# A change to a kernel

A Trainium2 kernel in raw Bass. Each change is traced through the code before it is run; then its result is given, and at the end why.

## The inputs

From the reference program:

~~~python
D_MODEL = 1024
BATCH = 1
SEQ = 512
DEPTH = 2
GRID_W = 64
Q_BLOCK = 128
ROPE_THETA = 10000.0
EPS = 1e-6
GQA_HEADS = 8
GQA_KV_HEADS = 2
GQA_GROUP = GQA_HEADS // GQA_KV_HEADS
GQA_HEAD_DIM = 64
GQA_WIDTH = GQA_HEADS * GQA_HEAD_DIM
GQA_KV_WIDTH = GQA_KV_HEADS * GQA_HEAD_DIM
MLA_HEADS = 8
MLA_Q_RANK = 256
MLA_KV_RANK = 128
MLA_NOPE_DIM = 64
MLA_ROPE_DIM = 32
MLA_V_DIM = 64
MLA_QK_DIM = MLA_NOPE_DIM + MLA_ROPE_DIM
MLA_WIDTH = MLA_HEADS * MLA_V_DIM
MIX_WIDTH = GQA_WIDTH + MLA_WIDTH
IN_SIZES = (GQA_WIDTH, GQA_KV_WIDTH, GQA_KV_WIDTH, MLA_Q_RANK, MLA_KV_RANK + MLA_ROPE_DIM)
IN_WIDTH = sum(IN_SIZES)
IN_OFFSETS = tuple(int(v) for v in np.cumsum(IN_SIZES)[:-1])
MEM_TOKENS = 256
MEM_HEADS = 4
MEM_HEAD_DIM = 128
MEM_WIDTH = MEM_HEADS * MEM_HEAD_DIM
N_EXPERTS = 16
EXPERT_FF = 512
EC_CAPACITY_FACTOR = 2
CTX_LEN = 256
N_GROUPS = 4
GROUP_W = D_MODEL // N_GROUPS
HEAD_DIM = 64
N_HEADS = GROUP_W // HEAD_DIM
NA_WIN_ROWS = 8
NA_WIN_COLS = 16
def setup_inputs(seed=0):
    out = dict(first_inputs(seed))
    for name, value in second_inputs(seed + 1).items():
        if name != "x":
            out[name + "_2"] = value
    return out
def setup_inputs(seed=0):
    import zlib
    import numpy as np
    out = dict(_drawn_inputs(seed))
    spreads = {}
    factors = {'gqa_q_norm': 3.982,
     'gqa_k_norm': 3.686,
     'mla_q_norm': 3.524,
     'out_norm_gqa': 2.927,
     'out_norm_mla': 3.155,
     'ln_mem': 8.0,
     'ln_mem_kv': 8.0,
     'ln_ffn': 3.695,
     'ln_final': 2.809,
     'norm1_g_2': 7.996,
     'norm2_g_2': 4.569,
     'na_rpb_2': 41.251,
     'sgu_ln_g_2': 8.0,
     'sgu_ln_b_2': 8.0,
     'sgu_b_2': 8.0,
     'diff_lq1_2': 8.0,
     'diff_lk1_2': 8.0,
     'diff_lq2_2': 8.0,
     'diff_lk2_2': 8.0,
     'diff_subln_g_2': 64.0,
     'final_g_2': 9.061}
    for name, (base, spread) in spreads.items():
        noise = np.random.default_rng([zlib.crc32(name.encode()), seed]).standard_normal(out[name].shape)
        drawn = base * np.exp(spread * noise) if base else spread * noise
        out[name] = __import__('jax').numpy.asarray(drawn.astype(out[name].dtype))
    for name, factor in factors.items():
        out[name] = (out[name] * factor).astype(out[name].dtype)
    return out
~~~

## The kernel

This version passes the check below. Parts that the changes do not touch are left out, as marked.

~~~python
import math
from contextlib import ExitStack
import numpy as np
import concourse.bass as bass
from concourse import mybir
from concourse.alu_op_type import AluOpType as ALU
F32 = mybir.dt.float32
F32R = mybir.dt.float32r
ACT = mybir.ActivationFunctionType
AX = mybir.AxisListType.X
ADD, MUL, SUB, MAX = ALU.add, ALU.mult, ALU.subtract, ALU.max
P = 128
D = 1024
KD = D // P
T = 512
TB = T // P
CT = 256
L = 2
EPS = 1e-6
# ... lines 20 to 22 left out
EXPERTS, CAP, FF = 16, 64, 512
PAIRS = EXPERTS // 2
# ... lines 25 to 29 left out
AHEAD = 3
SLABS = 8
CHUNK = 2048
# ... lines 33 to 58 left out
N2 = _at
# ... lines 60 to 152 left out
def in_blocks(name, a):
    lead, (rows, cols) = a.shape[:-2], a.shape[-2:]
    parts = []
    for (r0, r1), (c0, c1) in CUTS[name]:
# ... lines 157 to 163 stand in the diff
    def __init__(self, known, sems):
        self.known, self.sems, self.at = known, sems, {}
    def put(self, key, value):
        assert key not in self.at, key
        self.at[key] = value
    def after(self, key):
        sem, value = self.known[key] if self.known is not None else ("tensor_step", 1)
        return self.sems[sem], value
class Done:
    def __init__(self, steps, name):
        self.steps, self.name, self.count = steps, name, 0
    def __call__(self, *keys):
        self.count += 1
        for key in keys:
            self.steps.put(key, (self.name, self.count))
        return self.steps.sems[self.name], 1
    def meet(self, name):
        self.steps.put(("meet", name, self.name), (self.name, self.count))
        if self.steps.known is None:
            return []
        others = [self.steps.known["meet", name, o] for o in ENGINES if o != self.name]
        return [(self.steps.sems[o], value) for o, value in others if value > 0]
class Ring:
    def __init__(self, steps, name, slots):
        self.steps, self.name, self.slots, self.n, self.owner, self.former = steps, name, slots, 0, {}, None
    def take(self, key):
        slot = self.n % len(self.slots)
        self.n += 1
        self.former = self.free(self.owner[slot]) if slot in self.owner else None
        self.owner[slot] = key
        self.steps.put(("slot", self.name, key), slot)
        return self.slots[slot]
    def take_pair(self, key):
        self.n += self.n % 2
        slot = self.n % len(self.slots)
        self.n += 2
        formers = [self.free(self.owner[i]) for i in (slot, slot + 1) if i in self.owner]
        self.owner[slot] = self.owner[slot + 1] = key
        self.steps.put(("slot", self.name, key), slot)
        return self.pairs[slot // 2], formers
    def get(self, key):
        known = self.steps.known
        return self.slots[0 if known is None else known[("slot", self.name, key)]]
    def get_pair(self, key):
        known = self.steps.known
        return self.pairs[0 if known is None else known[("slot", self.name, key)] // 2]
    def free(self, key):
        return ("free", self.name, key)
def build(nc, A, known):
    ctx = ExitStack()
    with ctx:
        def sem(name):
            return ctx.enter_context(nc.semaphore(name))
        tensor_step, vector_step, scalar_step, pool_step = (sem(n) for n in ENGINES)
        sems = dict(zip(ENGINES, (tensor_step, vector_step, scalar_step, pool_step)))
        st = Steps(known, sems)
        after = st.after
        NW = 8
        HI_SLOTS = (5, 6, 7)
# ... lines 223 to 229 left out
        def sb(name, n, dtype=F32, stack=ctx):
            return stack.enter_context(nc.sbuf_tensor(name, [P, n], dtype))
# ... lines 232 to 235 left out
        X = sb("x", KD * T)[:, :].rearrange("p (k t) -> p k t", k=KD)
# ... lines 237 to 239 left out
        with ExitStack() as place:
            sb("below_block_high", HI_SLOTS[0] * CHUNK, stack=place)
            HI = sb("block_tokens_high", len(HI_SLOTS) * CHUNK, F32R, place)[:, :].rearrange("p (k t) -> p k t", k=KD)
# ... lines 243 to 252 left out
        def mat(name, k=P, m=P):
            i = MATS.index(name) * P
            return mats[0:k, i:i + m]
# ... lines 256 to 258 left out
        class Carve:
            def __init__(self, at=0):
                self.at = at
            def __call__(self, *dims):
                n = int(np.prod(dims))
                self.at += n
                assert self.at <= ARENA, (self.at, ARENA)
                return self.shaped(arena[:, self.at - n:self.at], dims)
            def shaped(self, a, dims):
                if len(dims) == 2:
                    a = a.rearrange("p (a b) -> p a b", a=dims[0])
                elif len(dims) == 3:
                    a = a.rearrange("p (a b c) -> p a b c", a=dims[0], b=dims[1])
                return a
            def rounded(self, name, *dims):
                at = self.at
                self(*dims)
                return self.shaped(rounded(name, at, self.at - at)[:, :], dims)
            def ring(self, name, n, *dims):
                return Ring(st, name, [self(*dims) for _ in range(n)])
        PB = Ring(st, "PB", banks[0:6])
        PB.pairs = [p[:, :] for p in pairs[0:3]]
        PO = Ring(st, "PO", banks[6:8])
        W = Ring(st, "W", [w[:, :] for w in weights])
# ... lines 283 to 322 left out
        for l in range(L):
            def conditioned(q, a, b):
                if l == 0:
                    for k in range(a, b):
                        ada_chunk(l, q, k)
# ... lines 328 to 337 left out
            conditioned(1, 0, AHEAD)
            if l == 0:
                chunk(("feat", l), fo[:, o:o + 4 * CT + 256], 4 * CT + 256)
            else:
                chunk(("feat", l), fo[:, o + 4 * CT:o + 4 * CT + 256], 256)
# ... lines 343 to 361 stand in the diff
            outs(1)
            outs(3)
            for n, (kind, s, i) in enumerate(ff_chunks()):
# ... lines 365 to 375 left out
        WF = lambda key: ("free", "W", key)
# ... lines 377 to 410 left out
        for n, key in enumerate(load_order):
# ... lines 412 to 431 left out
        used = []
# ... lines 433 to 438 stand in the diff
            return KD - 1 if tag[0] in ("mem", "moe", "fin1", "fin2", "n2x", "n2c") or tag in (("n1x", 1), ("n1c", 1)) else 0
        def paired(c, tag, nk, p_slots, t_slots, spread=None):
            return dict(RB=Ring(st, "RB" + tag, spread) if spread else c.ring("RB" + tag, 1, T), RS=c.ring("RS" + tag, 3, 8), PR=c.ring("PR" + tag, p_slots, nk),
                        PT=[c.ring(f"PT{h}" + tag, n, nk // P, P) for h, n in enumerate(t_slots)], ST=c.ring("ST" + tag, 6, 1))
        def turned(S, u):
            return S["PT"][u[4]] if isinstance(S["PT"], list) else S["PT"]
        B = {}
        for l in range(L):
# ... lines 447 to 463 left out
            b.update(HH=c.rounded(f"mem_tokens_high{l}", KD, T), O=c(4, T), OH=c.rounded(f"mem_out_high{l}", 4, T),
                     OL=Carve(34 * T).rounded(f"mem_out_low{l}", 4, T))
            b.update(common(c, t))
            b.update(paired(c, t, CT, 4, (6,)))
            B["mem", l] = b
# ... lines 469 to 474 stand in the diff
            b["XI"] = c.ring("XI" + t, 2, KD, 2 * P)
            b["OT"] = Ring(st, "OT" + t, [c.rounded(f"one_hot_turned{l}_{i}", T) for i in range(2)])
# ... lines 477 to 483 left out
        c = Carve()
        C = c(KD, CT)
        vec2 = c(N2)
        ADA = [c(48, 2) for _ in range(L)]
# ... lines 488 to 494 stand in the diff
            c = Carve(base2)
            H = c(KD, T + CT)
            Y2 = c(2, T + CT)
            com = common(c, f".b2{l}", 2, 2)
            base3 = c.at
# ... lines 500 to 505 stand in the diff
            c = Carve(base3)
            t = f".sgu{l}"
            B["sgu", l] = dict(U=c(2, T + CT), VS=c(6, 256), XH=Ring(st, "XH" + t, com["SQ"].slots), GS=Ring(st, "GS" + t, com["Y"].slots),
                               BN=c(6, 8), ST=c(8, 8), TM=com["N"], **com)
# ... lines 510 to 535 left out
        def v2(name, l=None, k=0, rows=P, n=1):
            o = V2[name if l is None else (name, l)] + k
            return vec2[0:rows, o:o + n]
# ... lines 539 to 575 left out
        def _(eng):
            done = Done(st, "tensor_step")
            meet = done.meet
            def weight(key):
                assert key in slot_of and key not in used, key
                used.append(key)
                eng.wait_ge(*after(("w", key)))
                return as_dims(weights[slot_of[key]], dims_of[key])
# ... lines 584 to 624 left out
            mm = lambda o, a, b, first=True, last=True: eng.matmul(o, a, b, start=first, stop=last, skip_group_check=True)
            tr = lambda o, a, rows=P: eng.transpose(o, a, mat("ident", rows, rows))
# ... lines 627 to 636 left out
            def norm_sum(tag, S, k, nk, ones, n=T, ring=PO):
                first = summed_first(tag)
                if k < first - 1:
                    return
                if first and k == first - 1:
                    eng.wait_ge(*after(("summed", tag)))
                    ring.take(("ms", tag))
                    if ring.former:
                        eng.wait_ge(*after(ring.former))
                    mm(ring.get(("ms", tag))[:, 0:n], mat(ones), S["AC"].get(tag)[:, 0:n], True, False).then_inc(*done(S["AC"].free(tag)))
                    return
                eng.wait_ge(*after(("sq", tag, k)))
                if k == 0:
                    ring.take(("ms", tag))
# ... lines 651 to 658 stand in the diff
            def turn(u, S, blocks, ready="p"):
                eng.wait_ge(*after((ready, u)))
# ... lines 661 to 726 left out
            for l in range(L):
# ... lines 728 to 790 left out
                        tile(("S", u), [S["QM"].get((l, h))[0:QK, q * P:q * P + P]], [S["KM"].get((l, h))[0:QK, :]],
                             free=(S["QM"].free((l, h)), S["KM"].free((l, h))) if q == TB - 1 else ())
# ... lines 793 to 817 left out
                nxt = ("mem", l)
# ... lines 819 to 854 left out
                    tile(("S", pu + (0,)), [S["QT"][:, j, q * P:q * P + P]], [S["KT"][:, j, :]], n=CT)
# ... lines 856 to 957 left out
                def in_proj(p):
# ... lines 959 to 962 left out
                    for n in ("w_gate", "w_up"):
# ... lines 964 to 966 left out
                        for kh in range(2):
# ... lines 968 to 972 left out
                            i.then_inc(*done(*[WF((n, l, p, kh, hf)) for hf in range(2)], *((("out", (n, l, p)),) if kh else ()), *((S["XI"].free((l, p // 2)),) if kh and n == "w_up" and p % 2 else ())))
                def turn_hidden(p):
                    eng.wait_ge(*after(("hh", l, p)))
# ... lines 976 to 981 left out
                def down(p):
                    eng.wait_ge(*after(("htc", l, p)))
                    h = S["HT"].get((l, p))
                    for ch in range(2):
# ... lines 986 to 992 left out
                        i.then_inc(*done(("out", ("y", l, p, ch)), *[WF(("w_down", l, p, ch, hf)) for hf in range(2)], *((S["HT"].free((l, p)),) if ch else ())))
                def scatter(p):
                    for ch in range(2):
                        eng.wait_ge(*after(("yc", l, p, ch)))
                    eng.wait_ge(*after(("otc", l, p)))
# ... lines 998 to 1005 stand in the diff
                for p in range(PAIRS):
                    in_proj(p)
                    if p + 2 < PAIRS:
                        gather(p // 2 + 1, p % 2)
                    routes(p)
                    if l and p == PAIRS - 1:
                        meet("block2")
                    if p + 2 >= PAIRS:
                        scatter(p - 1)
                    turn_hidden(p)
                    if 0 < p < PAIRS - 2:
# ... lines 1017 to 1044 stand in the diff
                    if n == 1 or l == 0:
                        norm_sum((f"n{n}c", l), S, k, KD, "one1024", CT)
            for l in range(L):
# ... lines 1048 to 1056 stand in the diff
                HX, HC = [[(S["HI"][:, k, cols], S["HT"][:, k, cols]) for k in range(KD)] for cols in (slice(0, T), slice(T, T + CT))]
                def project(key, name, js=range(2), ctx_too=True, w=None, then=(), free=None):
# ... lines 1059 to 1073 left out
                        tile3((key, l, c), [(S["HI"][:, k, c * P:c * P + P], S["HT"][:, k, c * P:c * P + P]) for k in range(KD)],
                              [(w[0][:, k, :], w[1][:, k, :]) for k in range(KD)], 256, free=(WF((name, l)),) if c == nb - 1 else ())
# ... lines 1076 to 1257 left out
                for n, (kind, s, i) in enumerate(ff_chunks()):
# ... lines 1259 to 1265 left out
                    if kind == "ff1" and s == 0:
                        XP, CP = [[(S["HH"][:, k, cols], S["HL"][:, k, cols]) for k in range(KD)] for cols in (slice(0, T), slice(T, T + CT))]
                        ms = range(2 * i, 2 * i + 2)
                        if i == 0:
                            first = wh, wl
# ... lines 1271 to 1302 left out
        def _(eng):
# ... lines 1304 to 1309 left out
                eng.preload_act_table_set("natural_log_exp_and_others")
            def squares(tag, S, srcs, n=T, needs=None):
# ... lines 1312 to 1318 stand in the diff
                    act(s[:, 0:n], a, ACT.Square).then_inc(*done(("sq", tag, k)))
            def root(tag, S, ring=PO, n=T, bias=None):
                eng.wait_ge(*after(("out", ("ms", tag))))
                y = S["Y"].take(tag)[:, 0:n]
                if S["Y"].former:
                    eng.wait_ge(*after(S["Y"].former))
                act(y, ring.get(("ms", tag))[:, 0:n], ACT.Ln, bias=eps() if bias is None else bias).then_inc(*done())
                eng.wait_ge(scalar_step, done.count)
                act(y, y, ACT.Exp, scale=-0.5).then_inc(*done(("y", tag)))
                eng.wait_ge(scalar_step, done.count)
# ... lines 1329 to 1375 left out
            def split_high(key):
                eng.wait_ge(*after(("w", key)))
                if high_former[key]:
                    eng.wait_ge(*after(high_former[key]))
                act(parts_of(key)[0], raw_of(key)).then_inc(*done(("high", key)))
# ... lines 1381 to 1392 left out
            for l in range(L):
# ... lines 1394 to 1544 left out
                for p in range(PAIRS):
# ... lines 1546 to 1559 left out
                        eng.wait_ge(*after(S["HT"].former))
                    copy(h, ("ht", l, p), PB.get(("ht", l, p)).rearrange("p (f s) -> p f s", f=4), ("htc", l, p))
# ... lines 1562 to 1567 stand in the diff
                    if l and p == 4:
                        eng.wait_ge(*after(("vec2",)))
                        act(CE.rearrange("p a b -> p (a b)"), v2("cond", n=16), ACT.Tanh, scale=0.5).then_inc(*done(("ce",)))
                        for i in range(L):
# ... lines 1572 to 1589 stand in the diff
                        act(s, X[:, k, :], ACT.Square, scale=final[:, k:k + 1]).then_inc(*done(("sq", ("n1x", 0), k)))
                else:
                    squares(("mix", 1), S, [X[:, k, :] for k in range(KD)], needs=lambda k: ("x", ("moe", l), k))
            def mod_squares(n, l, S, both):
# ... lines 1594 to 1597 left out
                for k in range(KD):
                    for r in range(1 + both):
# ... lines 1600 to 1605 left out
                        act(s[:, 0:(T, CT)[r]], (X, C)[r][:, k, :], ACT.Square).then_inc(*done(("sq",) + key))
            def mod_shift(n, l, H, both, parts=None, then=None):
                for r in range(2 if both else 1):
                    tag = (f"n{n}{'xc'[r]}", l)
                    cols = slice(0, T) if r == 0 else slice(T, T + CT)
                    for k in range(KD):
                        eng.wait_ge(*after(("h", tag, k)))
                        dst = H if parts is None else parts
# ... lines 1614 to 1637 stand in the diff
                H = S["H"]
# ... lines 1639 to 1658 stand in the diff
                for i, (cols, n) in enumerate(((slice(0, T), T), (slice(T, T + CT), CT))[:1 + both]):
                    for j in range(2):
                        key = ("fa", l, j, "c") if i else ("fa", l, j)
                        copy(S["AT"][:, j, cols], key, PB.get(key)[:, 0:n], ("fac", l, j, i))
                for c in range(nb):
# ... lines 1664 to 1669 stand in the diff
                    for j in js:
                        for i in range(1 + both):
                            cols = (slice(0, T), slice(T, T + CT))[i]
                            eng.wait_ge(*after(("yy", l, g, j, i)))
                            act(S["YH"][g][:, j, cols], S["YG"][:, j, cols]).then_inc(*done(("yh", l, g, j, i)))
                for i in range(1 + both):
                    for j in range(2):
                        key = ("fyc", l, j) if i else ("fy", l, j)
                        eng.wait_ge(*after(("out", key)))
                        act(S["YH"][0][:, j, (slice(0, T), slice(T, T + CT))[i]], PB.get(key)[:, 0:(T, CT)[i]]).then_inc(*done(("yh", l, 0, j, i)))
# ... lines 1680 to 1858 left out
                root(("n2x", l), S)
                if both:
                    root(("n2c", l), S, n=CT)
# ... lines 1862 to 1871 stand in the diff
                        hid = S["HID"].take((l, s))
                        if S["HID"].former:
# ... lines 1874 to 1895 left out
        def _(eng):
            done = Done(st, "vector_step")
            meet = done.meet
            stt = lambda o, a, s, b, p, q: eng.scalar_tensor_tensor(out=o, in0=a, scalar=s, in1=b, op0=p, op1=q)
            tt = eng.tensor_tensor
            ts = eng.tensor_scalar
# ... lines 1902 to 1926 left out
            def rstd(tag, S, ring=PO, n=T, eps=EPS):
                eng.wait_ge(*after(("y", tag)))
                y = S["Y"].get(tag)[:, 0:n]
                newton(y, ring.get(("ms", tag))[:, 0:n], S["N"][:, 0:n], src_free=(ring.free(("ms", tag)),), eps=eps)
                return y
# ... lines 1932 to 1942 left out
                    eng.tensor_reduce(s[:, 0:1], PB.get(("S", u))[:, 0:n], AX, MAX, negate=True).then_inc(*done(("nb", u)))
# ... lines 1944 to 1950 left out
                    eng.tensor_copy(pt[:, 0:blocks, :], PB.get_pair(("T", u))[:, 0:blocks * P].rearrange("p (c q) -> p c q", c=blocks)).then_inc(*done(PB.free(("T", u)), ("pt", u, 0)))
# ... lines 1952 to 1982 left out
            def split_low(key):
                eng.wait_ge(*after(("high", key)))
                high, low = parts_of(key)
                tt(low, raw_of(key), high, SUB).then_inc(*done(("split", key)))
# ... lines 1987 to 1993 left out
            for l in range(L):
# ... lines 1995 to 2149 left out
                ts(S["WB"][E, :], S["WA"][E, :], 0.0, None, ALU.is_lt).then_inc(*done(("sel", l)))
# ... lines 2151 to 2157 left out
                stt(S["POS"], PB.get(key)[:, 0:TB * EXPERTS].rearrange("p (c e) -> p c e", c=TB), 1.0, S["MK"], ADD, MUL).then_inc(*done(PB.free(key)))
                eng.wait_ge(vector_step, done.count)
                ts(S["POS"], S["POS"], -1.0, None, ADD).then_inc(*done())
# ... lines 2161 to 2168 left out
                tt(S["AFP"][:, :, :, 1], S["AF"], S["AFP"][:, :, :, 0], SUB).then_inc(*done(("afp", l)))
                def gates(p):
                    key = ("gt", l, p)
                    eng.wait_ge(*after(("out", key)))
                    for hf in range(2):
                        r = slice(CAP * hf, CAP * hf + CAP)
# ... lines 2175 to 2180 stand in the diff
                        stt(S["YL"][:, cols], PB.get(key), S["GT"][:, p:p + 1], S["YH"][:, cols], MUL, SUB).then_inc(*done(PB.free(key), ("yc", l, p, ch)))
                def combine(p):
                    for k in range(KD):
                        key = ("sc", l, p, k)
                        eng.wait_ge(*after(("out", key)))
# ... lines 2186 to 2206 stand in the diff
                        lam_init = 0.8 - 0.6 * math.exp(-0.3 * i)
                        eng.wait_ge(*after(("lame", i)))
                        tt(s[:, 4:5], s[:, 3:4], s[:, 2:3], SUB).then_inc(*done())
                        eng.wait_ge(vector_step, done.count)
                        ts(s[:, 4:5], s[:, 4:5], -lam_init, None, ADD).then_inc(*done())
                        eng.wait_ge(vector_step, done.count)
                        ts(s[:, 5:6], v2("subln", i), 1.0 - lam_init, None, MUL).then_inc(*done())
                        eng.wait_ge(vector_step, done.count)
                for p in range(PAIRS):
                    t = S["TH"].get((l, p))
                    eng.wait_ge(*after(("th", l, p)))
                    stt(t, t, 1.0, PB.get(("w_gate", l, p)), ADD, MUL).then_inc(*done(PB.free(("w_gate", l, p))))
# ... lines 2219 to 2223 left out
                    stt(h, t, 0.5, PB.get(("w_up", l, p)), MUL, MUL).then_inc(*done(PB.free(("w_up", l, p)), S["TH"].free((l, p)), ("hh", l, p)))
                    eng.wait_ge(vector_step, done.count)
                    gates(p)
                    if p:
                        combine(p - 1)
                    expert_low(p)
                    if l and p == 2:
# ... lines 2231 to 2238 stand in the diff
                eng.wait_ge(*other)
            def block_low(l, S):
                for k in range(KD):
                    eng.wait_ge(*after(("hh", ("n1x", l), k)))
                    stt(S["HT"][:, k, 0:T], S["H"][:, k, 0:T], ADA[l][:, k, 0:1], S["HI"][:, k, 0:T], ADD, SUB).then_inc(*done(("h2", ("n1x", l), k)))
            def mod_norm(n, l, S, H, both, parts=None, then=None):
                for r in range(2 if both else 1):
# ... lines 2246 to 2249 left out
                    for k in range(KD):
                        stt(H[:, k, cols], (X, C)[r][:, k, :], (G1, G2)[n - 1][l][:, k, r:r + 1], y, MUL, MUL).then_inc(*done(("h", tag, k), *((S["Y"].free(tag),) if k == KD - 1 else ())))
                    for k in range(KD if n == 2 else 0):
                        eng.wait_ge(*after(("hh", tag, k)))
                        stt(parts["HL"][:, k, cols], H[:, k, cols], ADA[l][:, 24 + k, r:r + 1], parts["HH"][:, k, cols], ADD, SUB).then_inc(*done(("h2", tag, k)))
# ... lines 2255 to 2258 left out
            def ada_columns(l, q, ring):
# ... lines 2260 to 2262 left out
                for r in range(2):
                    tt(ADA[l][:, 16 * q:16 * q + 16, r].rearrange("p (g c) -> p g c", g=4), src[:, :, :, r], v2("ada_b", l, 16 * q, n=16).rearrange("p (g c) -> p g c", g=4), ADD).then_inc(*done(*((ring.free(key),) if r else ())))
                    eng.wait_ge(vector_step, done.count)
            def ada_gain(l, n):
                g, at, name = ((G1, 8, "norm1"), (G2, 32, "norm2"))[n - 1]
                for r in range(2):
                    stt(g[l][:, :, r], ADA[l][:, at:at + 8, r], 1.0, v2(name, l, n=8), ADD, MUL).then_inc(*done(*((("adag", l, n),) if r else ())))
                eng.wait_ge(vector_step, done.count)
            for l in range(L):
                both = l == 0
                S = B["four", l]
                if l:
                    split_low(("w_four", l))
                    for other in meet(("four", l)):
# ... lines 2277 to 2283 stand in the diff
                    tt(final[:, 2 * KD:3 * KD], G1[0][:, :, 0], gf, MUL).then_inc(*done())
                    eng.wait_ge(vector_step, done.count)
                    tag = ("n1x", 0)
                    for k in range(KD):
                        stt(S["H"][:, k, 0:T], X[:, k, :], final[:, 2 * KD + k:2 * KD + k + 1], y, MUL, MUL).then_inc(*done(("h", tag, k), *((S["Y"].free(tag),) if k == KD - 1 else ())))
# ... lines 2289 to 2294 stand in the diff
                nb = 6 if both else 4
                def add_out(g, ms=range(KD)):
                    last = g == 3
                    for m in ms:
                        key = ("o2", l, g, m)
                        eng.wait_ge(*after(("out", key)))
                        stt(X[:, m, :], PB.get(key), ADA[l][:, 16 + m, 0:1], X[:, m, :], MUL, ADD).then_inc(*done(PB.free(key), *((("x", ("o2", l), m),) if last else ())))
                        if both:
                            key = ("o2c", l, g, m)
                            eng.wait_ge(*after(("out", key)))
                            stt(C[:, m, :], PB.get(key)[:, 0:CT], ADA[l][:, 16 + m, 1:2], C[:, m, :], MUL, ADD).then_inc(*done(PB.free(key), *((("c", ("o2", l), m),) if last else ())))
                def branch_low(g, js=range(2)):
                    for j in js:
                        for i in range(1 + both):
                            cols = (slice(0, T), slice(T, T + CT))[i]
                            eng.wait_ge(*after(("yh", l, g, j, i)))
                            tt(S["YL"][:, j, cols], S["YG"][:, j, cols], S["YH"][g][:, j, cols], SUB).then_inc(*done(("y2", l, g, j, i)))
                for i in range(1 + both):
                    for j in range(2):
# ... lines 2314 to 2316 left out
                        tt(S["YL"][:, j, cols], PB.get(key)[:, 0:(T, CT)[i]], S["YH"][0][:, j, cols], SUB).then_inc(*done(PB.free(key), ("y2", l, 0, j, i)))
# ... lines 2318 to 2381 left out
                for j in range(2):
                    for i in range(1 + both):
# ... lines 2384 to 2387 left out
                        bias = v2("sgu_b", l, 128 * j, n=128).unsqueeze(1).broadcast_to([P, n, P])
# ... lines 2389 to 2393 left out
                begun = meet(("na", l))
# ... lines 2395 to 2423 left out
                        eng.tensor_tensor_reduce(p[:, 0:T], PB.get(("S", u)), S["BM"].get(u), -1.0, 3.0e38, ADD, ALU.min,
                                                 s[:, 0:1]).then_inc(*done(PB.free(("S", u)), S["BM"].free(u)))
# ... lines 2426 to 2547 left out
        def _(eng):
# ... lines 2549 to 2559 left out
            def add_squares(S, tags):
                first = summed_first(tags[0][0])
                for k in range(1, first):
                    for tag, n in tags:
                        if k == 1:
# ... lines 2565 to 2571 stand in the diff
                for k in range(KD):
                    eng.wait_ge(*after(("hs", ("n1c", l), k)))
                    eng.tensor_tensor(S["HT"][:, k, cols], S["H"][:, k, cols], S["HI"][:, k, cols], SUB).then_inc(*done(("h2", ("n1c", l), k)))
            for l in range(L):
# ... lines 2576 to 2689 left out
        put(two, V2["lam", l], np.tile(np.concatenate([v[n][l] for n in ("diff_lq1_2", "diff_lk1_2", "diff_lq2_2", "diff_lk2_2")]), (P, 1)))
# ... lines 2691 to 2694 left out
    put(two, V2["cond"], np.stack([tiles(v["c_2"][0]), tiles(v["c_ctx_2"])], 2).reshape(P, -1))
# ... lines 2696 to 2699 left out
def kernel(**inputs):
# ... lines 2701 to 2711 left out
    bias = v["na_rpb_2"][..., off]
# ... lines 2713 to 2726 left out
~~~

## The check

Each version is built for the chip and then run in the instruction-level simulator with its race detector on. The run must end, and the outputs must be finite and agree with the reference within bounds. A version can fail by a data race, a semaphore race, a deadlock, NaN or inf, wrong values, a read of memory that it has not written, or a refusal by the build. The simulator fills memory that was never written with NaN and refuses most reads of bytes that still belong to an earlier tile.

## Change 1, to the kernel above

~~~diff
--- before.py
+++ after.py
@@ -157,7 +157,7 @@
         b = a[..., r0:r1, c0:c1].reshape(*lead, (r1 - r0) // P, P, c1 - c0)
         parts.append(np.swapaxes(b, -3, -2).reshape(*lead, -1))
     return np.ascontiguousarray(np.concatenate(parts, -1))
-KEPT = -(-(KD * CT + N2 + 4 * KD + 512 + 64 + L * (2 * 48 + 4 * KD + 8)) // 64) * 64
+KEPT = -(-(KD * CT + N2 + 34 * KD + 512 + L * (2 * 48 + 4 * KD + 8)) // 64) * 64
 ARENA = KEPT + 4 * KD * (T + CT) + 2 * (T + CT)
 ENGINES = ("tensor_step", "vector_step", "scalar_step", "pool_step")
 class Steps:
@@ -343,19 +343,20 @@
             chunk(("cos_n", l), fo[:, 0:TB * T], TB, T)
             chunk(("sin_n", l), fo[:, TB * T:2 * TB * T], TB, T)
             cols("w_u", 1024)
+            conditioned(1, AHEAD, AHEAD + 1)
             cols("w_sv", 1280)
-            conditioned(1, AHEAD, AHEAD + 3)
+            conditioned(1, AHEAD + 1, AHEAD + 4)
             outs(0)
-            conditioned(1, AHEAD + 3, KD)
+            conditioned(1, AHEAD + 4, KD)
+            conditioned(2, 0, 1)
             cols("w_nq", 256)
-            conditioned(2, 0, 2)
+            conditioned(2, 1, 3)
             cols("w_nk", 512)
-            conditioned(2, 2, 3)
             chunk(("w_s", l), A["sgu_wT"][l], 4, P)
             outs(2)
-            conditioned(2, 3, 5)
+            conditioned(2, 3, 6)
             cols("w_nv", 768)
-            conditioned(2, 5, KD)
+            conditioned(2, 6, KD)
             cols("w_dv", 2048)
             cols("w_dq", 1536)
             cols("w_dk", 1792)
@@ -433,6 +434,8 @@
         def common(c, tag, sq=3, sums=1):
             parts = dict(SQ=c.ring("SQ" + tag, sq, T), Y=c.ring("Y" + tag, 2, T), N=c(T), SUMS=c(sums, T))
             return dict(parts, AC=Ring(st, "AC" + tag, [parts["SUMS"][:, i, :] for i in range(sums)]))
+        def squares_of(tag, S):
+            return S["SQW"] if tag in (("mix", 1), ("n1x", 0)) else S["SQC"] if tag == ("n1c", 0) else S["SQ"]
         def summed_first(tag):
             if tag in (("mix", 1), ("n1x", 0)):
                 return 4
@@ -469,6 +472,7 @@
             t = f".moe{l}"
             c = Carve(KEPT if l else 0)
             b = dict(H=(Carve(0) if l else c)(KD, T), HNH=c.rounded(f"rows_high{l}", TB, D))
+            b["SQW"] = Ring(st, "SQW" + t, [Carve(c.at - (KD - k) * T)(T) for k in range(KD)])
             low_at = c.at
             b["HNL"], b["HN"] = c.rounded(f"rows_low{l}", TB, D), Carve(low_at)(TB, D)
             b["OH"] = c.rounded(f"one_hot{l}", TB, EXPERTS * CAP)
@@ -488,7 +492,7 @@
         G1 = [c(KD, 2) for _ in range(L)]
         G2 = [c(KD, 2) for _ in range(L)]
         LAM = [c(8) for _ in range(L)]
-        CS, CE, AD, AD2 = c(KD, 2), c(KD, 2), c(512), c(64)
+        CS, CE, AD = c(KD, 32), c(KD, 2), c(512)
         base2 = KEPT
         assert c.at <= base2
         for l in range(L):
@@ -500,6 +504,8 @@
             HT = Carve(base2).rounded(f"block_tokens_low{l}", KD, T + CT)
             YL = Carve(base2 + KD * (T + CT)).rounded(f"branch_low{l}", 2, T + CT)
             YH = [Carve(at).rounded(f"branch_high{l}_{i}", 2, T + CT) for i, at in enumerate((base3 + 9 * T, base2, base2 + 2 * (T + CT)))]
+            com["SQW"] = Ring(st, f"SQW.b2{l}", [H[:, k, 0:T] for k in range(KD)])
+            com["SQC"] = Ring(st, f"SQC.b2{l}", [H[:, k, T:T + CT] for k in range(KD)])
             com.update(H=H, HI=HI, HT=HT, YG=Y2, YL=YL, YH=[YH[0], YH[1], YH[0], YH[2]])
             B["four", l] = dict(AT=c(2, T + CT), UV=c(6, 2, 256), **com)
             assert c.at <= base3 + 9 * T
@@ -651,8 +657,40 @@
                     if ring.former:
                         eng.wait_ge(*after(ring.former))
                 o = ring.get(("ms", tag))
-                i = mm(o[:, 0:n], mat(ones), S["SQ"].get((tag, k))[:, 0:n], k == 0, k == nk - 1)
-                i.then_inc(*done(S["SQ"].free((tag, k)), *((("out", ("ms", tag)),) if k == nk - 1 else ())))
+                i = mm(o[:, 0:n], mat(ones), squares_of(tag, S).get((tag, k))[:, 0:n], k == 0, k == nk - 1)
+                i.then_inc(*done(squares_of(tag, S).free((tag, k)), *((("out", ("ms", tag)),) if k == nk - 1 else ())))
+            def ada(l, q, k, ring):
+                if k == 0:
+                    ring.take(("ada", l, q))
+                    if ring.former:
+                        eng.wait_ge(*after(ring.former))
+                    eng.wait_ge(*after(("cs",)))
+                o = ring.get(("ada", l, q))
+                w = weight(("ada", l, q, k))
+                for g in range(4):
+                    i = mm(o[32 * g:32 * g + 32, :], CS[:, k, :], w[:, 512 * g:512 * g + 512], k == 0, k == KD - 1)
+                i.then_inc(*done(WF(("ada", l, q, k)), *((("out", ("ada", l, q)),) if k == KD - 1 else ())))
+            def ada_turn(l, q, ring):
+                eng.wait_ge(*after(("ad", l, q)))
+                o = ring.take(("adT", l, q))
+                if ring.former:
+                    eng.wait_ge(*after(ring.former))
+                for c in range(4):
+                    i = tr(o[:, c * P:c * P + P], AD[:, c * P:c * P + P])
+                i.then_inc(*done(("out", ("adT", l, q))))
+            def entry_sums(tag, S):
+                first = summed_first(tag)
+                ring = squares_of(tag, S)
+                o = PO.take(("ms", tag))
+                if PO.former:
+                    eng.wait_ge(*after(PO.former))
+                for k in range(first, KD - 1):
+                    eng.wait_ge(*after(("sq", tag, k)))
+                    mm(o, mat("one1024"), ring.get((tag, k)), k == first, False).then_inc(*done(ring.free((tag, k))))
+                eng.wait_ge(*after(("summed", tag)))
+                mm(o, mat("one1024"), S["AC"].get(tag), False, False).then_inc(*done(S["AC"].free(tag)))
+                eng.wait_ge(*after(("sq", tag, KD - 1)))
+                mm(o, mat("one1024"), ring.get((tag, KD - 1)), False, True).then_inc(*done(ring.free((tag, KD - 1)), ("out", ("ms", tag))))
             def norm_sums(tag, S, ks, nk, ones, n=T, ring=PO):
                 for k in ks:
                     norm_sum(tag, S, k, nk, ones, n, ring)
@@ -998,8 +1036,6 @@
                     for k in range(KD):
                         tile(("sc", l, p, k), [y[:, k * P:k * P + P] for y in (S["YH"], S["YL"])], [S["OT"].get((l, p))] * 2,
                              free=(("scattered", l, p), S["OT"].free((l, p))) if k == KD - 1 else ())
-                        if p == PAIRS - 1 and k >= 2:
-                            norm_sum(nxt, NS, k - 2, KD, "one1024")
                 nxt, NS = (("n1x", 0), B["four", 0]) if l else (("mix", 1), S)
                 for half in range(2):
                     gather(0, half)
@@ -1017,28 +1053,13 @@
                         scatter(p - 1)
                     down(p)
                 if l:
-                    norm_sums(("n1c", 0), NS, range(KD), KD, "one1024", CT)
+                    for k in range(3):
+                        ada(0, 0, k, PO)
                 scatter(PAIRS - 1)
-                norm_sums(nxt, NS, range(KD - 2, KD), KD, "one1024")
-            def ada(l, q, k, ring):
-                if k == 0:
-                    ring.take(("ada", l, q))
-                    if ring.former:
-                        eng.wait_ge(*after(ring.former))
-                    eng.wait_ge(*after(("cs",)))
-                o = ring.get(("ada", l, q))
-                w = weight(("ada", l, q, k))
-                for g in range(4):
-                    i = mm(o[32 * g:32 * g + 2, :], CS[:, k, :], w[:, 512 * g:512 * g + 512], k == 0, k == KD - 1)
-                i.then_inc(*done(WF(("ada", l, q, k)), *((("out", ("ada", l, q)),) if k == KD - 1 else ())))
-            def ada_turn(l, q, ring):
-                eng.wait_ge(*after(("ad", l, q)))
-                o = ring.take(("adT", l, q))
-                if ring.former:
-                    eng.wait_ge(*after(ring.former))
-                for c in range(4):
-                    i = tr(o[:, c * P:c * P + P], AD[:, c * P:c * P + P])
-                i.then_inc(*done(("out", ("adT", l, q))))
+                if l:
+                    for k in range(3, 6):
+                        ada(0, 0, k, PO)
+                entry_sums(nxt, NS)
             def norm_pairs(n, l, S, ks):
                 for k in ks:
                     norm_sum((f"n{n}x", l), S, k, KD, "one1024")
@@ -1048,9 +1069,11 @@
                 S = B["four", l]
                 H = S["H"]
                 if l == 0:
-                    for k in range(KD):
+                    for k in range(6, KD):
                         ada(0, 0, k, PO)
+                    norm_sums(("n1c", 0), S, range(2), KD, "one1024", CT)
                     ada_turn(0, 0, PB)
+                    norm_sums(("n1c", 0), S, range(2, KD), KD, "one1024", CT)
                 else:
                     meet(("four", l))
                 both = l == 0
@@ -1312,7 +1335,7 @@
                 for k, a in enumerate(srcs):
                     if needs:
                         eng.wait_ge(*after(needs(k)))
-                    r, key = (S["AC"], tag) if k == 0 and summed_first(tag) else (S["SQ"], (tag, k))
+                    r, key = (S["AC"], tag) if k == 0 and summed_first(tag) else (squares_of(tag, S), (tag, k))
                     s = r.take(key)
                     if r.former:
                         eng.wait_ge(*after(r.former))
@@ -1562,6 +1585,13 @@
                     eng.wait_ge(*after(("gt", l, p)))
                     if p:
                         eng.wait_ge(*after(("scattered", l, p - 1)))
+                    if p == PAIRS - 1 and l == 0:
+                        split_high(("w_in", 1, 0))
+                    if p == PAIRS - 1 and l:
+                        for other in meet("block2"):
+                            eng.wait_ge(*other)
+                        eng.wait_ge(*after(("ctx",)))
+                        squares(("n1c", 0), B["four", 0], [C[:, k, :] for k in range(KD)], n=CT)
                     for ch in range(2):
                         eng.wait_ge(*after(("out", ("y", l, p, ch))))
                         act(S["YH"][:, 512 * ch:512 * ch + 512], PB.get(("y", l, p, ch)), scale=S["GT"][:, p:p + 1]).then_inc(*done(("yh", l, p, ch)))
@@ -1572,18 +1602,12 @@
                             eng.wait_ge(*after(("lamd", i)))
                             act(LAM[i][:, 2:4], LAM[i][:, 0:2], ACT.Exp).then_inc(*done(("lame", i)))
                 exp_set()
-                if l == 0:
-                    split_high(("w_in", 1, 0))
                 S4 = B["four", 0]
                 if l:
-                    for other in meet("block2"):
-                        eng.wait_ge(*other)
-                    eng.wait_ge(*after(("ctx",)))
-                    squares(("n1c", 0), S4, [C[:, k, :] for k in range(KD)], n=CT)
                     eng.wait_ge(*after(("final_scale",)))
                     for k in range(KD):
                         eng.wait_ge(*after(("x", ("moe", l), k)))
-                        r, key = (S4["AC"], ("n1x", 0)) if k == 0 else (S4["SQ"], (("n1x", 0), k))
+                        r, key = (S4["AC"], ("n1x", 0)) if k == 0 else (S4["SQW"], (("n1x", 0), k))
                         s = r.take(key)
                         if r.former:
                             eng.wait_ge(*after(r.former))
@@ -1614,24 +1638,23 @@
                         act(dst[:, k, cols], H[:, k, cols], ACT.Identity, bias=ADA[l][:, (0 if n == 1 else 24) + k, r:r + 1]).then_inc(*done(("h2" if parts is None else "hh", tag, k)))
                     if then and r == 0:
                         then()
-            def block_high(l, S):
-                H, HI = S["H"], S["HI"]
-                for r, tag in enumerate((("n1x", l), ("n1c", l))):
-                    cols = slice(0, T) if r == 0 else slice(T, T + CT)
-                    for k in range(KD):
-                        eng.wait_ge(*after(("h", tag, k)))
-                        act(HI[:, k, cols], H[:, k, cols], ACT.Identity, bias=ADA[l][:, k, r:r + 1]).then_inc(*done(("hh", tag, k)))
+            def block_high(l, S, r):
+                H, HI, tag = S["H"], S["HI"], (("n1x", l), ("n1c", l))[r]
+                cols = slice(0, T) if r == 0 else slice(T, T + CT)
+                for k in range(KD):
+                    eng.wait_ge(*after(("h", tag, k)))
+                    act(HI[:, k, cols], H[:, k, cols], ACT.Identity, bias=ADA[l][:, k, r:r + 1]).then_inc(*done(("hh", tag, k)))
+            def context_shift(l, S):
+                H, tag, cols = S["H"], ("n1c", l), slice(T, T + CT)
                 eng.wait_ge(scalar_step, done.count)
                 for k in range(KD):
                     act(H[:, k, cols], H[:, k, cols], ACT.Identity, bias=ADA[l][:, k, 1:2]).then_inc(*done(("hs", tag, k)))
             def ada_rows(l, q, ring):
                 eng.wait_ge(*after(("out", ("ada", l, q))))
-                eng.wait_ge(*after(("ad0",)))
                 if (l, q) != (0, 0):
                     eng.wait_ge(*after(("out", ("adT", l, q - 1) if q else ("adT", 0, 2))))
-                for g in range(4):
-                    act(AD[32 * g:32 * g + 2, :], ring.get(("ada", l, q))[32 * g:32 * g + 2, :]).then_inc(*done(*((("ad", l, q), ring.free(("ada", l, q))) if g == 3 else ())))
-                    eng.wait_ge(scalar_step, done.count)
+                act(AD, ring.get(("ada", l, q))).then_inc(*done(("ad", l, q), ring.free(("ada", l, q))))
+                eng.wait_ge(scalar_step, done.count)
             for l in range(L):
                 both = l == 0
                 S = B["four", l]
@@ -1639,20 +1662,22 @@
                 if l:
                     mod_squares(1, l, S, True)
                     root(("n1x", l), S)
-                    root(("n1c", l), S, n=CT)
                     for other in meet(("four", l)):
                         eng.wait_ge(*other)
+                    root(("n1c", l), S, n=CT)
                     for n in range(3):
                         eng.wait_ge(*after(hi_former[l][n]))
-                    block_high(l, S)
+                    block_high(l, S, 0)
                 else:
-                    root(("n1c", 0), S, n=CT)
                     root(("n1x", 0), S, bias=v1("eps_squared"))
                     ada_rows(0, 0, PO)
                     split_high(("w_four", 0))
                     for n in range(3):
                         eng.wait_ge(*after(hi_former[l][n]))
-                    block_high(l, S)
+                    root(("n1c", 0), S, n=CT)
+                    block_high(l, S, 0)
+                    block_high(l, S, 1)
+                    context_shift(l, S)
                 nb = 6 if both else 4
                 if both:
                     pass
@@ -1664,6 +1689,9 @@
                     for j in range(2):
                         copy(S["UV"][:, c, j, :], ("uv", l, c, j), PB.get(("uv", l, c, j))[:, 0:256], ("uvc", l, c, j))
                 split_high(("w_u", l))
+                if not both:
+                    block_high(l, S, 1)
+                    context_shift(l, S)
                 if both:
                     squares(("fin1",), S, [X[:, k, :] for k in range(KD)])
                 def branch_high(g, js=range(2)):
@@ -1862,10 +1890,10 @@
                 mod_shift(2, l, S["H"], both, S["HH"], lambda: high(1))
                 for n, (kind, s, i) in enumerate(order):
                     a = n - 1 - ADA_AT
-                    if l == 0 and a > 0 and a % KD == 0 and a <= 3 * KD:
-                        ada_rows(1, a // KD - 1, PO)
                     if 0 < n < len(order) - 1:
                         high(n + 1)
+                    if l == 0 and 0 <= a < 3 * KD and a % KD == KD - 1:
+                        ada_rows(1, a // KD, PO)
                     if kind == "ff2":
                         continue
                     if i == 0:
@@ -2175,6 +2203,8 @@
                         eng.tensor_reduce(S["GT"][r, p:p + 1], PB.get(key)[r, 2 * hf:2 * hf + 2], AX, ADD).then_inc(*done(*((PB.free(key), key) if hf else ())))
                     eng.wait_ge(vector_step, done.count)
                 def expert_low(p):
+                    if p == PAIRS - 1 and l == 0:
+                        split_low(("w_in", 1, 0))
                     for ch in range(2):
                         cols, key = slice(512 * ch, 512 * ch + 512), ("y", l, p, ch)
                         eng.wait_ge(*after(("yh", l, p, ch)))
@@ -2186,21 +2216,21 @@
                         tt(X[:, k, :], X[:, k, :], PB.get(key), ADD).then_inc(*done(PB.free(key), *((("x", ("moe", l), k),) if p == PAIRS - 1 else ())))
                 def conditions():
                     eng.wait_ge(*after(("vec2",)))
-                    eng.memset(AD, 0.0).then_inc(*done(("ad0",)))
+                    eng.memset(CS, 0.0).then_inc(*done())
                     eng.wait_ge(vector_step, done.count)
                     for i in range(L):
                         lam = v2("lam", i, n=128).rearrange("p (a b) -> p a b", a=4)
                         for z in range(2):
-                            tt(AD2[:, 32 * z:32 * z + 32], lam[:, 2 * z, :], lam[:, 2 * z + 1, :], MUL).then_inc(*done())
+                            tt(AD[:, 32 * z:32 * z + 32], lam[:, 2 * z, :], lam[:, 2 * z + 1, :], MUL).then_inc(*done())
                             eng.wait_ge(vector_step, done.count)
-                            eng.tensor_reduce(LAM[i][:, z:z + 1], AD2[:, 32 * z:32 * z + 32], AX, ADD).then_inc(*done(*((("lamd", i),) if z else ())))
+                            eng.tensor_reduce(LAM[i][:, z:z + 1], AD[:, 32 * z:32 * z + 32], AX, ADD).then_inc(*done(*((("lamd", i),) if z else ())))
                             eng.wait_ge(vector_step, done.count)
                 def conditions_done():
                     flat = lambda a: a.rearrange("p a b -> p (a b)")
                     eng.wait_ge(*after(("ce",)))
-                    stt(flat(CS), flat(CE), 1.0, v2("cond", n=16), ADD, MUL).then_inc(*done())
+                    stt(flat(CE), flat(CE), 1.0, v2("cond", n=16), ADD, MUL).then_inc(*done())
                     eng.wait_ge(vector_step, done.count)
-                    ts(flat(CS), flat(CS), 0.5, None, MUL).then_inc(*done(("cs",)))
+                    ts(CS[:, :, 0:2], CE, 0.5, None, MUL).then_inc(*done(("cs",)))
                     eng.wait_ge(vector_step, done.count)
                     for i in range(L):
                         s = LAM[i]
@@ -2231,8 +2261,6 @@
                         conditions()
                     if l and p == 6:
                         conditions_done()
-                if l == 0:
-                    split_low(("w_in", 1, 0))
                 begun = meet("block2") if l else []
                 combine(PAIRS - 1)
             for other in begun:
@@ -2277,7 +2305,6 @@
                         eng.wait_ge(*other)
                     mod_norm(1, l, S, S["H"], True, S)
                 else:
-                    yc = rstd(("n1c", 0), S, PO, CT)
                     y = rstd(("n1x", 0), S, PO, T, EPS * EPS)
                     ada_columns(0, 0, PB)
                     ada_gain(0, 1)
@@ -2289,6 +2316,7 @@
                     split_low(("w_four", 0))
                     block_low(0, S)
                     tag = ("n1c", 0)
+                    yc = rstd(tag, S, PO, CT)
                     for k in range(KD):
                         stt(S["H"][:, k, T:T + CT], C[:, k, :], G1[0][:, k, 1:2], yc, MUL, MUL).then_inc(*done(("h", tag, k), *((S["Y"].free(tag),) if k == KD - 1 else ())))
                 split_low(("w_u", l))
@@ -2565,7 +2593,7 @@
                             eng.wait_ge(*after(("sq", tag, 0)))
                         eng.wait_ge(*after(("sq", tag, k)))
                         a = S["AC"].get(tag)[:, 0:n]
-                        eng.tensor_tensor(a, a, S["SQ"].get((tag, k))[:, 0:n], ADD).then_inc(*done(S["SQ"].free((tag, k)), *((("summed", tag),) if k == first - 1 else ())))
+                        eng.tensor_tensor(a, a, squares_of(tag, S).get((tag, k))[:, 0:n], ADD).then_inc(*done(squares_of(tag, S).free((tag, k)), *((("summed", tag),) if k == first - 1 else ())))
                         eng.wait_ge(pool_step, done.count)
             def context_low(l):
                 S, cols = B["four", l], slice(T, T + CT)
~~~

### Trace

1. Hunks in the diff's order.
- `KEPT`: `4*KD + 512 + 64` becomes `34*KD + 512`.
- Load order: `conditioned(1, ...)` and `conditioned(2, ...)` split at other places.
- `squares_of` picks SQW, SQC or SQ.
- moe gets an `SQW` ring of 8 slots over `HNH`.
- `CS` grows to (8, 32), `AD2` goes away.
- Block 2 gets `SQW` and `SQC` over `H`.
- Tensor: `ada` writes 32 rows per group, `entry_sums` is new, the sums leave `scatter`, and ada k 0..5 move around the last scatter.
- Tensor, block 2: ada 6 and 7, then the n1c sums around `ada_turn`.
- Scalar: at `p == PAIRS - 1`, `split_high` (l = 0), or `meet("block2")` plus the context squares (l = 1), now stand inside the expert loop.
- Scalar: `block_high` split by r, `context_shift` new, `ada_rows` in one activation.
- Scalar: root of n1c later, `ada_rows(1, ...)` one chunk earlier.
- Vector: `split_low(("w_in", 1, 0))` moves into `expert_low(7)`, memset of `CS` replaces that of `AD`, `conditions_done` goes through `CE`, n1c `rstd` later.
- Pool: `add_squares` reads through `squares_of`.

2. `KEPT`. The new columns are CS 8*32 = 256, CE 16, AD 512, a total of 784. The formula gives 34*8 + 512 = 784. The old one was 16 + 16 + 512 + 64 = 608 and 4*8 + 576 = 608. Both agree, so `assert c.at <= base2` is not endangered. The arena grows by 176 words before rounding, at most 192 words or 768 bytes. The SBUF total cannot be formed, because lines declaring other tensors are left out.

3. moe `SQW`. `HNH` is TB*D = 4096 words and KD*T = 4096, so slot k is `c.at - (8 - k)*512`: slot 0 starts exactly at HNH and slot 7 ends at its end. Is HNH still read by a gather when the squares land? `squares(("mix", 1), ..., needs=lambda k: ("x", ("moe", l), k))` waits on an x that vector produces in `combine(7)`, after `out` of `("sc", 0, 7, k)`. The last gather is issued by tensor at p = 5, and the Trainium skill's TensorE page says matmuls start and complete in program order. The reads are over before the writes.

4. Block 2 overlays. `H` starts at KEPT with row 768, so it covers KEPT .. KEPT + 6144. moe 1 has HNH at KEPT .. KEPT + 4096 and HNL at KEPT + 4096 .. KEPT + 8192. `SQC` slot k is at KEPT + 768k + 512, for instance k = 5: KEPT + 4352, inside HNL. The context squares therefore need all gathers to have finished before scalar writes. The only order available in the new place is `meet("block2")`, whose waits need examining for each engine.

5. Tensor's part of the meet. In the loop, p = 7: `in_proj(7)`, no gather, `routes(7)`, then `meet("block2")`. Its count includes every gather and `in_proj`, and the tensor instructions up to that point need nothing from scalar's yh of pair 7. `down(7)` and `scatter(7)` come later in tensor's stream. So scalar's wait on tensor_step can be met.

6. Vector's part. `Done.meet` stores `("meet", name, self.name)` as `(self.name, self.count)`, the count of increments issued so far in that engine's program. For vector the printed lines are, after the loop over p:
`begun = meet("block2") if l else []`
`combine(PAIRS - 1)`.
The diff keeps that line at the indentation of the `for p` loop, after `conditions_done()`; only the two lines of `split_low` before it go. So the stored count contains all of `expert_low(7)`.

7. What does `expert_low(7)` need? For ch = 0 and 1 it runs `eng.wait_ge(*after(("yh", l, p, ch)))`, then the `stt` into `S["YL"]` with `.then_inc(*done(PB.free(key), ("yc", l, p, ch)))`. Let V be vector's count at ("yc", 1, 7, 1). The meet value is at least V. Vector cannot reach V before scalar has raised its count to that of ("yh", 1, 7, 1).

8. Scalar, l = 1, p = 7, after the change:
- `eng.wait_ge(*after(("scattered", l, p - 1)))`
- `for other in meet("block2"): eng.wait_ge(*other)`
- `squares(("n1c", 0), ...)`
- then `for ch in range(2)`: wait on out y and `act(S["YH"]...).then_inc(*done(("yh", l, p, ch)))`.
The list that `meet` returns holds the other engines of `ENGINES` with value above 0, vector_step among them, with value >= V. Scalar stops there until vector_step >= V.

9. Can this wait be met by something else? Is there a second yh producer? The key ("yh", 1, 7, ch) is put once (`assert key not in self.at`), by this activation. Could vector's count reach V from earlier increments? Each `done` adds 1 in program order and the two `stt` of pair 7 lie inside the count, so V is missing at least those two. Could the meet be a no-op? With `known` None it returns [], but the final build has `known` set and returns the waits. Scalar waits for V, and V waits for scalar's yh(1, 7, 1). The cycle is closed.

10. The former position confirms the reading: the removed lines had the same meet after the loop and after `exp_set()`, when both yh of pair 7 had been issued, and vector could then reach its meet. Trip p = 6 for l = 1 does not enter the new branch and runs as before. For l = 0 the branch is `split_high(("w_in", 1, 0))`, with `split_low` at the start of `expert_low(7)`: vector waits on ("high", ...) that scalar issues before the yh, with no wait in the other direction among the printed lines.

11. Remaining places, briefly. `ada` uses `o[32*g:32*g+32]` from `CS[:, k, :]` of 32 columns; columns 2..31 are zeroed by `eng.memset(CS, 0.0)` before `ts(CS[:, :, 0:2], CE, ...)` signals ("cs",), so all 128 rows that `act(AD, ...)` reads are written. PO order: ada(0, 0) one slot, ms of n1x the other, ms of n1c again the first, freed by `ada_rows(0, 0, PO)`, which scalar issues before the n1c root. `AD` is used by `conditions` at p = 2 for the lambda products, and `ada_rows` comes much later, behind ("cs",) through the ada matmuls. In `entry_sums` the start flag is at k = 4 and the stop at k = 7, with AC in between. All of these come after the stop found above or do not alter it.

12. Weighing: the overlays and the 32-row ada close on printed lines. Scalar's wait on vector's block2 count, placed in front of the yh activations that this count depends on, cannot be met on any schedule and depends on no left-out line. The forecast is a deadlock in the second layer's last expert pair, before any output is compared.

Verdict before the run: it deadlocks (chance of passing: 3 in 100).

### Result

The version deadlocked.

~~~text
DeadlockException: Deadlock detected!
simulate(): machine quiescent with 15 timeline(s) still parked — deadlock:
  Core 0: DVE waits for ACT, ACT waits for DVE.
  Core 0: DVE is stuck at I-25518 (TensorScalarPtr, kernel.py:1927): scalar_step (Sem102) is 764 and must be >= 773. ACT I-20859 (Activation, kernel.py:1329) would add 1, but comes 1 instruction after I-20858, where ACT is stuck; 8
~~~

## Trying a fix

Steps 7 to 9 found it. ACT holds 764; eight context squares and yh(1, 7, 0) make DVE's 773, so ACT stands at "block2". The message is cut after "8". Vector's meet must precede expert_low(7); moving it there keeps the squares ahead of yh.

~~~diff
--- before.py
+++ after.py
@@ -2257,4 +2257,5 @@
                     if p:
                         combine(p - 1)
+                    begun = meet("block2") if l and p == PAIRS - 1 else []
                     expert_low(p)
                     if l and p == 2:
@@ -2262,5 +2263,4 @@
                     if l and p == 6:
                         conditions_done()
-                begun = meet("block2") if l else []
                 combine(PAIRS - 1)
             for other in begun:
~~~

Vector's count now ends at combine(6), which needs only scatter(6), already awaited by scalar through ("scattered", 1, 6). expert_low(7) no longer guards the overlay, but its YL, YH and GT are in use while gathers still read HNH and HNL, so they should lie outside SQC. Remaining risks are pool's left-out meet and the later, not yet reached block 2 reordering; the printed waits there look satisfiable. Chance of passing: 77 in 100.

The patched version passed the check.

The run confirms that the cycle is gone and nothing behind it fails in the simulator; the patched version was not run on a chip. The patch cures the fault and keeps the context squares ahead of pair 7's yh. The stored count still takes in `combine(6)`. The printed message breaks off before it names ACT's wait, but it says that ACT waits for DVE, and DVE is already past `gates(7)`, so of scalar's printed waits on vector before the first context square only the meet is left open. The placement of `YL`, `YH` and `GT` guesses at left-out lines, and no hunk was tested alone.

## Why change 1 failed

The deciding rule comes from the code: `Done.meet` stores `self.count` at the point of the call, and every engine that waits on the returned list waits for all increments issued before that point. A stored count must therefore contain nothing that waits for work standing behind the other engine's wait.

Before the change, scalar's meet stood after the expert loop, behind both yh activations of pair 7, so vector could finish `expert_low(7)` and reach its mark.

A chip would hang as well: the waits are in the program, and the Trainium skill's page on debugging hangs lists unsatisfiable semaphore waits as a cause (not run).

The trace in hindsight. The forecast of a deadlock was right, and steps 6 to 9 decided it. Recounted, the numbers hold: 784 and 608 words, growth 176 before rounding, 4096 words of `HNH`, `SQC` slot 5 at KEPT + 4352, last gather at p = 5. The message adds that vector already stops at ch = 0, before the ch = 1 wait on which step 7 builds V. Step 4 is wrong that `meet("block2")` is the only order available in the new place: scalar's wait on `("scattered", l, p - 1)` stands just before it, and tensor reaches that increment for pair 6 only after every gather. The pass of the patched version supports the closings of steps 3 and 11 in the simulator. No second fault showed.

To carry over. When one engine's rendezvous wait is moved ahead of work that another engine consumes, check that the count the other engine stores for the rendezvous was taken before it waits for that work.
